# A change to a kernel

A Trainium2 kernel in Tile. Each change is traced through the code before it is run; then its result is given, and at the end why.

## The inputs

From the reference program:

~~~python
D_MODEL = 1024
BATCH = 1
SEQ = 1024
DEPTH = 1
D_MIX = D_MODEL
EPS = 1e-6
NEG = -1e30
FORCE = 1e6
F_FLOOR = 1e-30
NSA_HEADS = 8
NSA_KV_GROUPS = 2
NSA_HD = 64
CMP_LEN = 32
CMP_STRIDE = 16
CMP_HID = 256
SEL_BLOCK = 64
SEL_TOPK = 16
SEL_QBLOCK = 32
WINDOW = 512
WIN_QBLOCK = 128
HG_HEADS = 4
HG_DK = 128
HG_DV = 128
HG_CHUNK = 64
D_FF = 2752
NSA_WIDTH = NSA_HEADS * NSA_HD
HG_WIDTH = HG_HEADS * HG_DV
KV_W = NSA_KV_GROUPS * NSA_HD
IN_SIZES = (NSA_WIDTH, KV_W, KV_W, KV_W, KV_W, KV_W, KV_W, NSA_HEADS * 3,
            HG_HEADS * HG_DK, HG_HEADS * HG_DK, HG_WIDTH, HG_WIDTH)
IN_COLS = sum(IN_SIZES)
IN_SPLITS = tuple(int(v) for v in np.cumsum(IN_SIZES)[:-1])
kernel_name = "hymba_nsa_hgrn2_macaron_alibi"
_drawn_inputs = setup_inputs
def setup_inputs(seed: int = 0) -> dict:
    key = jax.random.key(seed)
    ks = jax.random.split(key, 20)
    nrm = lambda k, shape, s: jax.random.normal(k, shape, jnp.float32) * s
    gain = lambda k, shape: 1.0 + 0.02 * jax.random.normal(k, shape, jnp.float32)
    L = DEPTH
    return {
        "x": jax.random.normal(ks[0], (BATCH, SEQ, D_MODEL), jnp.float32),
        "ffn1_norm": gain(ks[1], (L, D_MODEL)),
        "ffn1_w_gu": nrm(ks[2], (L, D_MODEL, 2 * D_FF), D_MODEL ** -0.5),
        "ffn1_w_down": nrm(ks[3], (L, D_FF, D_MODEL), D_FF ** -0.5),
        "mix_norm": gain(ks[4], (L, D_MODEL)),
        "w_in": nrm(ks[5], (L, D_MODEL, IN_COLS), D_MODEL ** -0.5),
        "cmp_pos_k": nrm(ks[6], (L, CMP_LEN, NSA_HD), 0.02),
        "cmp_pos_v": nrm(ks[7], (L, CMP_LEN, NSA_HD), 0.02),
        "cmp_k_w1": nrm(ks[8], (L, CMP_LEN * NSA_HD, CMP_HID), (CMP_LEN * NSA_HD) ** -0.5),
        "cmp_k_w2": nrm(ks[9], (L, CMP_HID, NSA_HD), CMP_HID ** -0.5),
        "cmp_v_w1": nrm(ks[10], (L, CMP_LEN * NSA_HD, CMP_HID), (CMP_LEN * NSA_HD) ** -0.5),
        "cmp_v_w2": nrm(ks[11], (L, CMP_HID, NSA_HD), CMP_HID ** -0.5),
        "hgrn_lower_bound": nrm(ks[12], (L, HG_HEADS * HG_DK), 0.1),
        "hgrn_out_norm": gain(ks[13], (L, HG_DV)),
        "w_out": nrm(ks[14], (L, D_MIX, D_MODEL), D_MIX ** -0.5),
        "ffn2_norm": gain(ks[15], (L, D_MODEL)),
        "ffn2_w_gu": nrm(ks[16], (L, D_MODEL, 2 * D_FF), D_MODEL ** -0.5),
        "ffn2_w_down": nrm(ks[17], (L, D_FF, D_MODEL), D_FF ** -0.5),
        "final_norm": gain(ks[18], (D_MODEL,)),
    }
def setup_inputs(seed=0):
    import zlib
    import numpy as np
    out = dict(_drawn_inputs(seed))
    spreads = {}
    factors = {'ffn1_norm': 5.719,
     'mix_norm': 4.62,
     'cmp_pos_k': 200.0,
     'cmp_pos_v': 200.0,
     'hgrn_out_norm': 19.886,
     'ffn2_norm': 21.707,
     'final_norm': 24.589}
    for name, (base, spread) in spreads.items():
        noise = np.random.default_rng([zlib.crc32(name.encode()), seed]).standard_normal(out[name].shape)
        drawn = base * np.exp(spread * noise) if base else spread * noise
        out[name] = __import__('jax').numpy.asarray(drawn.astype(out[name].dtype))
    for name, factor in factors.items():
        out[name] = (out[name] * factor).astype(out[name].dtype)
    return out
~~~

## The kernel

This version passes the check below. Parts that the changes do not touch are left out, as marked.

~~~python
import math
from contextlib import ExitStack, contextmanager, nullcontext
from itertools import chain
import numpy as np
import concourse.bass as bass
import concourse.tile as tile
from concourse import mybir
F32 = mybir.dt.float32
F32R = mybir.dt.float32r
I32 = mybir.dt.int32
U8 = mybir.dt.uint8
BF = mybir.dt.bfloat16
AF = mybir.ActivationFunctionType
OP = mybir.AluOpType
PSUM = bass.MemoryType.PSUM
DRAM = bass.MemoryType.DRAM
S, D, FF = 1024, 1024, 2752
NT = S // 128
KT = D // 128
EPS = 1e-6
def gu_cols(j):
# ... lines 22 to 28 stand in the diff
WIN["hv"] = [(2328, 2840)]
WOUT = {c: [(c * 512, c * 512 + 512)] for c in range(2)}
TILED = {"ffn1_w_gu": GU, "w_in": WIN, "w_out": WOUT, "ffn2_w_gu": GU}
def il(x, d=None):
    if d is None:
        return x.rearrange("p (a b) -> p b a", a=2)
    return x.rearrange("p (t a b) -> p t b a", a=2, b=d)
def ev(b, d=None):
    if d is None:
        return b.rearrange("p (b a) -> p a b", a=2)
    return b.rearrange("p (t b a) -> p t a b", a=2, b=d)
def nat(x, d=None):
    if d is None:
        return x.rearrange("p (a b) -> p a b", a=2)
    return x.rearrange("p (t a b) -> p t a b", a=2, b=d)
# ... lines 44 to 50 left out
def tiled(w, spec):
    out = []
    for cols in spec.values():
# ... lines 54 to 56 left out
        out.append(t.reshape(KT, 128, -1).transpose(1, 0, 2).reshape(-1))
    return np.concatenate(out)
def layout(inputs):
# ... lines 60 to 63 left out
    a["gt"] = np.concatenate([a[k][0].reshape(KT, 128).T for k in ("ffn1_norm", "mix_norm", "ffn2_norm")], axis=1)
# ... lines 65 to 67 left out
class Net:
    def __init__(self, tc, ins, out):
        self.tc, self.nc, self.i, self.out = tc, tc.nc, ins, out
        self.n = self.turn = 0
        self.off = {k: offsets(spec) for k, spec in TILED.items()}
    def wsrc(self, name, key):
        o, n = self.off[name][key]
        return self.i[name][o:o + n * D].rearrange("(p k c) -> p k c", p=128, k=KT)
    def nm(self, s):
        self.n += 1
        return f"{s}_{self.n}"
# ... lines 79 to 91 left out
    def load_gains_t(self):
        self.gt = self.cp.tile([128, 4 * KT], F32, name="gt")
        self.nc.scalar.dma_start(out=self.gt[:, :3 * KT], in_=self.i["gt"])
    def banks(self, ctx, **tags):
        self.ps = ctx.enter_context(self.tc.tile_pool(name=self.nm("ps"), bufs=1, space=PSUM, reuse_waits="tile"))
        self.tags = tags
    def bank2(self):
        self.turn = 1 - self.turn
        return self.bank("ba"[self.turn])
# ... lines 101 to 115 left out
    def ordered(self):
        ins = self.nc.cur_bb.bb.instructions
        n = len(ins)
        yield
        E = mybir.EngineType
        assert self.nc.cur_bb.bb.instructions is ins
        last = {}
        for k, i in enumerate(ins):
            if i.engine in (E.Activation, E.Pool, E.DVE, E.SP, E.PE):
                if k >= n and i.engine in last:
                    self.tc.add_manual_dep(i, last[i.engine].name, mybir.DependencyInfo(
                        mybir.DependencyClass.NoSync, mybir.DependencyReason.DATA), reason="ordered")
                last[i.engine] = i
    def bank(self, tag="a"):
        return self.ps.tile([128, 512], F32, name=self.nm("b"), tag=tag, bufs=self.tags[tag])
# ... lines 131 to 138 left out
    def mm3(self, ps, wh, wl, xh, xl, first, last, skip=False):
        mm, xh, xl = self.nc.tensor.matmul, il(xh), il(xl)
        mm(ps, wh, xh, start=first, stop=False, skip_group_check=skip)
        mm(ps, wh, xl, start=False, stop=False, skip_group_check=skip)
        mm(ps, wl, xh, start=False, stop=last, skip_group_check=skip)
# ... lines 144 to 153 left out
    def square(self, pool, src, acc):
        n = src.shape[-1]
        junk = pool.tile([128, D], BF, name=self.nm("jk"), tag="jk", bufs=1)
        self.nc.scalar.activation(out=junk[:, :n], in_=src, func=AF.Square, scale=D ** -0.5, accum_out=acc)
    def squares(self, pools, xs):
        out = []
        for kt, x in enumerate(xs):
            p, tag = pools[kt // 4]
            t = p.tile([128, 512], F32, name=self.nm("sq"), tag=tag, bufs=4)
            self.nc.scalar.activation(out=t[:], in_=x[:], func=AF.Square, scale=D ** -0.5)
            out.append(t)
# ... lines 165 to 167 left out
        for kt, t in enumerate(sq):
# ... lines 169 to 171 left out
    def scale_rows(self, rows, out, y, which=range(4)):
        nc = self.nc
        for i in which:
            r = y[:, i:i + 1]
            if i % 2:
                nc.scalar.activation(out=out[i][:], in_=rows[i][:], func=AF.Copy, scale=r)
            else:
                nc.vector.tensor_scalar(out[i][:], rows[i][:], r, None, op0=OP.mult)
# ... lines 180 to 183 left out
    def turned(self, rows, kt, tag):
        b = self.bank(tag)
# ... lines 186 to 188 left out
    def norm_cols(self, xs, xh, xl, half, tag, gi):
        nc = self.nc
        for kt in range(KT):
            b = self.turned(xs, kt, tag)
            g = self.gt[:, gi * KT + kt:gi * KT + kt + 1]
            hi = xh[kt // 2][half][:, kt % 2, :]
            nc.scalar.activation(out=hi, in_=b[:], func=AF.Copy, scale=g)
            nc.vector.scalar_tensor_tensor(out=xl[kt // 2][half][:, kt % 2, :], in0=b[:], scalar=g,
                                           in1=hi.bitcast(F32), op0=OP.mult, op1=OP.subtract)
            yield
    def rms_scales(self, pool, cpool, b, hr):
        nc = self.nc
        v = pool.tile([128, 8], F32, name=self.nm("v8"), tag="v8", bufs=1)
        nc.vector.tensor_scalar(out=v[:, :4], in0=b[:, 0:4], scalar1=EPS, scalar2=None, op0=OP.add)
        y = self.rsqrt(pool, b, 8, 1, "rs8")
        nc.vector.tensor_tensor(out=v[:, :4], in0=v[:, :4], in1=y[:, :4], op=OP.mult)
        nc.vector.tensor_tensor(out=v[:, 4:], in0=v[:, :4], in1=y[:, 4:], op=OP.mult)
        nc.vector.tensor_scalar(hr, y[:, :4], 0.5, None, op0=OP.mult)
        dg = []
        for s in (v[:, 4:], y[:, :4]):
            d = cpool.tile([128, 4, 128], F32, name=self.nm("dg"), tag="ct", bufs=4)
            nc.vector.tensor_tensor(out=d[:], in0=self.ident[:, None, :].to_broadcast([128, 4, 128]),
                                    in1=s[:, :, None].to_broadcast([128, 4, 128]), op=OP.mult)
            dg.append(d)
        return dg
    def on_all(self, b, out, dg, ones):
        self.nc.tensor.matmul(b[:], ones, dg[:].rearrange("p i t -> p (i t)"), start=True, stop=True)
        self.nc.scalar.activation(out=out, in_=b[:], func=AF.Copy)
    def warm(self, p):
# ... lines 218 to 220 left out
        nc.scalar.activation(out=z[:, 514:515], in_=z[:, 512:513], func=AF.Exp)
        b = self.bank2()
        for _ in range(9):
# ... lines 224 to 226 left out
        for half in halves:
            for kp in kps:
                for hl in range(2):
                    t[hl][kp][half] = pool.tile([128, 2, 512], F32R, name=self.nm("xT"), tag="xT", bufs=16)
        return t
    def wtile(self, pool, name, key, todo=None, bufs=2, raws=None, share=False):
        nc, W = self.nc, self.WW
        src = self.wsrc(name, key)
# ... lines 235 to 240 stand in the diff
            k = slice(k0, k0 + m)
            r = raw[k0 // 4][:, k0 % 4:k0 % 4 + m, :n]
            nc.sync.dma_start(out=r, in_=src[:, k])
            self.split(h[:, k], l[:, k], r, *how)
        if todo is None:
            for kh in range(2):
                part(kh * 4, 4, *(("act", "pool") if share and kh else ()))
        else:
            todo += [part]
# ... lines 250 to 256 stand in the diff
            t = p.tile([128, 1024], F32R, name=self.nm("wo"), tag="fl", bufs=2)
            src = self.wsrc(name, key)[:, n * k:n * k + n]
            nc.sync.dma_start(out=t[:, :512].bitcast(F32).rearrange("p (k c) -> p k c", k=n), in_=src)
            return t
        t = load(*todo[0])
        for at, (name, key, n, k) in enumerate(todo):
            nxt = load(*todo[at + 1]) if at + 1 < len(todo) else None
            yield
            lo, hi = t[:, :512], t[:, 512:]
            with self.late():
# ... lines 267 to 273 stand in the diff
            t = nxt
    def wqtile(self, pool, i, bufs=1):
        h, l = (pool.tile([128, KT * self.WW], F32R, name=self.nm(t), tag=t, bufs=bufs)[:, :1024] for t in ("wh", "wl"))
        for k, w in ((1, h), (0, l)):
            self.nc.sync.dma_start(out=w.bitcast(F32).rearrange("p (b c) -> p b c", b=2), in_=self.wqs[i][:, k])
        return [t.rearrange("p (k c) -> p k c", k=KT) for t in (h, l)]
    def wpages(self, cq, tile):
        h, l = [], []
        for kp in range(4):
            for o, w in ((512, h), (0, l)):
                t = tile()
                o += cq % 2 * 256
                self.nc.sync.dma_start(out=t.bitcast(F32).rearrange("p (k c) -> p k c", k=2),
                                       in_=self.wo[:, cq // 2, 2 * kp:2 * kp + 2, o:o + 256])
                w += [t[:, :256], t[:, 256:]]
        return h, l
    def wrows(self, c, kts, tile):
        w = {}
        for kt in kts:
            w[kt] = [tile(), tile()]
            for t, o in zip(w[kt], (512, 0)):
                self.nc.sync.dma_start(out=t.bitcast(F32), in_=self.wo[:, c, kt, o:o + 512])
        return w
    def wq_tile(self):
        return self.qp.tile([128, 512], F32R, name=self.nm("wq"), tag="qa", bufs=16)[:]
    def gemm_fm(self, ps, w, c0, n, x, half):
        for _ in self.gemm_fm_steps(ps, w, c0, n, x, half):
            pass
    def gemm_fm_steps(self, ps, w, c0, n, x, half):
        for kt in range(KT):
            self.mm3(ps, w[0][kt][:, c0:c0 + n], w[1][kt][:, c0:c0 + n],
                     x[0][kt // 2][half][:, kt % 2, :], x[1][kt // 2][half][:, kt % 2, :],
                     kt == 0, kt == KT - 1)
            if kt % 4 == 3:
                yield
    def gemm_fm2(self, ps0, ps1, w, x, half):
        for kt in range(KT):
            for i, ps in enumerate((ps0, ps1)):
                c = slice(i * 128, i * 128 + 128)
                self.mm3(ps, w[0][kt][:, c], w[1][kt][:, c],
                         x[0][kt // 2][half][:, kt % 2, :], x[1][kt // 2][half][:, kt % 2, :],
                         kt == 0, kt == KT - 1)
# ... lines 316 to 318 left out
    def x_split(self, o, kt, src, scale=None):
        nc = self.nc
        hi, lo = (t[:, kt % 2, :] for t in self.XO[o][kt % 4 // 2])
        if scale is None:
            self.split(hi, lo, src, "act")
        else:
            nc.scalar.activation(out=hi, in_=src, func=AF.Copy, scale=scale)
            nc.vector.scalar_tensor_tensor(out=lo, in0=src, scalar=scale, in1=hi.bitcast(F32), op0=OP.mult, op1=OP.subtract)
    def x_sums(self, xa, xb, gain, rho):
        nc = self.nc
        tt = lambda o, a, b, op: nc.vector.tensor_tensor(out=o[:], in0=a[:], in1=b[:], op=op)
        for kt in range(4):
            tt(xb[kt], xb[kt], rho, OP.mult)
            tt(xa[kt], xb[kt], xa[kt], OP.subtract)
            self.x_split(3, kt, xa[kt][:], gain(kt))
        for kt in range(4, 8):
            tt(xb[kt], xb[kt], rho, OP.mult)
            self.x_split(2, kt, xb[kt][:], gain(kt))
        yield
        for kt in range(4):
            for x, k in ((xa, kt), (xb, kt + 4), (xa, kt + 4), (xb, kt)):
                nc.scalar.activation(out=x[k][:], in_=x[k][:], func=AF.Copy, scale=gain(k))
# ... lines 341 to 343 left out
        for kt in range(4):
            tt(xb[kt], xb[kt + 4], xb[kt], OP.subtract)
            self.x_split(5, kt, xb[kt][:])
        for kt in range(4):
# ... lines 348 to 351 left out
        for kt in range(KT):
# ... lines 353 to 359 left out
        for kt in range(KT):
# ... lines 361 to 369 left out
        for kt in range(4):
# ... lines 371 to 373 left out
        for kt in range(4):
            tt(t[kt + 4], t[kt], xa[kt], OP.subtract)
            self.x_split(5, kt, t[kt + 4])
        for kt in range(4):
# ... lines 378 to 381 left out
        h, l = (pool.tile([128, 4, 128], F32R, name=self.nm("wp"), tag="wp", bufs=16) for _ in range(2))
# ... lines 383 to 390 left out
    def up_simple(self, pool, ws, j, raw, k=slice(0, 4), o=0, tile=None):
# ... lines 392 to 394 left out
                w = ws[j, e, o] = tile() if tile else [pool.tile([128, 4, 128], F32R, name=self.nm("wp"), tag="wp", bufs=16) for _ in range(2)]
# ... lines 396 to 398 left out
        s = lambda: pool.tile([128, 4, 128], F32, name=self.nm("ws"), tag="ws", bufs=3)
# ... lines 400 to 414 left out
        for kt in range(4):
# ... lines 416 to 418 left out
    def up_out(self, H, j, half, g, u, R, n=128, dve=False):
# ... lines 420 to 532 left out
    def up_strassen(self, cpool, j, w, nxt, R, H, sums):
# ... lines 534 to 538 left out
        P, Q, T = (self.bank2() for _ in range(3))
# ... lines 540 to 570 left out
    def down(self, pool, pool2, name, H, h, scale, final, after=(), wide=None, tail=0):
# ... lines 572 to 574 left out
        def add(half, t, c, src):
# ... lines 576 to 586 left out
        for n, (an, bn) in enumerate(stages):
# ... lines 588 to 636 left out
            for t in range(4):
                for a in left:
                    products(t, *a)
                if n in (1, 4, 5, 6):
                    half, c = {1: (1, 0), 4: (0, 0), 5: (0, 1), 6: (1, 1)}[n]
                    add(half, t, c, ev(bs[t][:]))
                    if n == 6:
                        final(half * 4 + t, c)
                    else:
                        later.setdefault((n + 1, t // 2), []).append(lambda a=(half * 4 + t, c): final(*a))
    def gemm_tm(self, ps, w, n, x, tt):
        for _ in self.gemm_tm_steps(ps, w, n, x, tt):
            pass
    def gemm_tm_steps(self, ps, w, n, x, tt):
        half, c0 = tt // 4, (tt % 4) * 128
        for kt in range(KT):
# ... lines 653 to 658 left out
            mm(ps, xl, wh, start=False, stop=kt == KT - 1)
            if kt % 4 == 3:
                yield
    def lower_bound(self, lb):
# ... lines 663 to 665 left out
        nc.scalar.activation(out=self.lbe[:], in_=self.lbe[:], func=AF.Exp)
    def mixer_consts(self, tp):
# ... lines 668 to 677 left out
        nc.vector.tensor_tensor(out=xf, in0=xf, in1=up, op=OP.mult)
# ... lines 679 to 685 left out
        for l in range(5):
# ... lines 687 to 689 left out
            nc.vector.scalar_tensor_tensor(out=k, in0=xf, scalar=float(2 * m), in1=up,
                                           op0=OP.is_lt, op1=OP.mult)
            self.lev.append(k)
# ... lines 693 to 695 left out
        nc.vector.tensor_tensor(out=e[:], in0=e[:], in1=r[:], op=OP.mult)
# ... lines 697 to 699 left out
        nc.vector.tensor_scalar(self.lb1[:], self.lb[:], -1.0, 1.0, op0=OP.mult, op1=OP.add)
        self.onorm = c.tile([128, 1], F32, name="onorm")
        nc.sync.dma_start(out=self.onorm[:], in_=self.i["hgrn_out_norm"].rearrange("o d -> d o"))
    def hgrn_proj(self, p, wp, x, hh, u, w=None):
        nc = self.nc
        w = w or self.wtile(wp, "w_in", ("qf", hh))
        for half in range(2):
            t = u[half]
            b = self.bank()
            yield from self.gemm_fm_steps(b[:], w, 0, 128, x, half)
            q = t["q"] = p.tile([128, 512], F32, name=self.nm("q"), tag="qfk", bufs=12)
            nc.scalar.activation(out=nat(q[:]), in_=ev(b[:]), func=AF.Sigmoid)
            nc.vector.tensor_tensor(out=nat(q[:]), in0=ev(b[:]), in1=nat(q[:]), op=OP.mult)
            b = self.bank()
            yield from self.gemm_fm_steps(b[:], w, 128, 128, x, half)
            f = t["f"] = p.tile([128, 512], F32, name=self.nm("f"), tag="qfk", bufs=12)
            k = t["k"] = p.tile([128, 512], F32, name=self.nm("k"), tag="qfk", bufs=12)
            nc.scalar.activation(out=nat(f[:]), in_=ev(b[:]), func=AF.Sigmoid)
            nc.scalar.activation(out=nat(k[:]), in_=ev(b[:]), func=AF.Sigmoid, scale=-1.0)
# ... lines 719 to 733 stand in the diff
        w = []
        for k0 in (0, 4):
            hl = [wp.tile([128, KT * self.WW], F32R, name=self.nm(t), tag=t, bufs=2)[:, :2048].rearrange("p (k c) -> p k c", k=4)
                  for t in ("wh", "wl")]
            for k in (0, 2):
                r = wp.tile([128, 4, self.WW], F32, name=self.nm("wr"), tag="wr", bufs=2)[:].rearrange("p k c -> p (k c)")[:, :1024]
# ... lines 740 to 743 left out
        for half in range(2):
            bs = [self.bank() for _ in range(4)]
            for kt in range(KT):
                for t, b in enumerate(bs):
                    c = slice(t * 128, t * 128 + 128)
                    self.mm3(b[:], x[0][kt // 2][half][:, kt % 2, c], x[1][kt // 2][half][:, kt % 2, c], *w[kt], kt == 0, kt == KT - 1)
                    if kt == KT - 1:
                        v = p.tile([128, 512], F32, name=self.nm("v"), tag="vg", bufs=8)
                        nc.scalar.activation(out=nat(v[:]), in_=ev(b[:]), func=AF.Copy)
                        vs.append(v)
                yield
    def hgrn_unit(self, p, t, vs, hh, half, states, sh, mo):
# ... lines 756 to 761 left out
        def score(l):
            b, m = self.bank("b"), max(32, 1 << l)
# ... lines 764 to 777 left out
        nc.vector.tensor_tensor(out=q[:], in0=q[:], in1=f[:], op=OP.mult)
        nc.vector.tensor_tensor(out=B, in0=b, in1=self.id32[:, None, :].to_broadcast([128, 4, 32]), op=OP.mult)
        yield
        F, o = f[:], 0
        for l in range(7):
# ... lines 783 to 788 left out
            nc.vector.tensor_tensor(out=qv, in0=qv, in1=F2[:, :, 0:1].to_broadcast([128, n, m]), op=OP.mult)
            nc.vector.tensor_tensor(out=kv, in0=kv, in1=F2[:, :, 1:2].to_broadcast([128, n, m]), op=OP.mult)
            nc.vector.tensor_tensor(out=ft[:, o:o + n], in0=F2[:, :, 0], in1=F2[:, :, 1], op=OP.mult)
            if l < 5:
                nc.vector.copy_predicated(out=B, mask=self.lev[l][:, None, :].to_broadcast([128, 4, 32]), data=b)
            elif l == 5:
                for i in range(0, 128, 32):
                    nc.scalar.activation(out=A[i:i + 32, :, i:i + 32], in_=B[i:i + 32], func=AF.Copy)
                for i in (0, 64):
                    nc.scalar.activation(out=A[i:i + 32, :, i + 32:i + 64], in_=b[i:i + 32], func=AF.Copy)
            else:
                for i in range(2):
                    nc.scalar.activation(out=A[0:64, i::2, 64:128], in_=b[i * 64:i * 64 + 64], func=AF.Copy)
# ... lines 802 to 804 left out
        b = self.bank("b")
# ... lines 806 to 808 left out
        KTt = p.tile([128, 4, 128], F32, name=self.nm("KT"), tag="KT", bufs=2)
        nc.scalar.activation(out=KTt[:], in_=b[:].rearrange("p (c t) -> p c t", c=4), func=AF.Copy)
        yield
        nst = 4 if half == 0 else 3
        ub = self.bank("b")
        for c in range(nst):
            mm(ub[:, c * 128:c * 128 + 128], KTt[:, c, :], v[c], start=True, stop=True)
        for c in range(nst):
            ns = p.tile([128, 128], F32, name=self.nm("st"), tag="st", bufs=8)
            us = ub[:, c * 128:c * 128 + 128]
            if states[-1] is None:
                nc.vector.tensor_copy(out=ns[:], in_=us)
            else:
                nc.vector.scalar_tensor_tensor(out=ns[:], in0=states[-1][:], scalar=F[:, c:c + 1], in1=us,
                                               op0=OP.mult, op1=OP.add)
            states.append(ns)
        sts = states[half * 4:half * 4 + 4]
        yield
        ob = self.bank("b")
        for c in range(4):
            s = slice(c * 128, c * 128 + 128)
            mm(ob[:, s], A[:, c, :], v[c], start=True, stop=sts[c] is None)
            if sts[c] is not None:
# ... lines 832 to 840 left out
        if not half:
            sh["r"] = self.rsqrt(p, sh["ss"][:], 8, 128, "hr", pre=nc.gpsimd)
        r = sh["r"][:, half * 4:half * 4 + 4]
        for c in range(4):
            nc.scalar.activation(out=o4[:, c, :], in_=ob[:, c * 128:c * 128 + 128], func=AF.Copy, scale=r[:, c:c + 1])
        yield
# ... lines 847 to 853 stand in the diff
        raw += [mop.tile([128, 1024], F32, name=self.nm("cr"), tag="mo", bufs=4) for _ in range(2)]
        for half in range(2):
            for s, r in enumerate(raw):
                b = self.bank()
                self.gemm_fm(b[:], w, s * 128, 128, x, half)
                nc.scalar.activation(out=nat(r[:, half * 512:half * 512 + 512]), in_=ev(b[:]), func=AF.Copy)
            yield
    def compress(self, p, hg, sp, raw):
        nc = self.nc
        mm = nc.tensor.matmul
        pos = hg.tile([32, 128], F32, name="pos", tag="st", bufs=8)
        nc.sync.dma_start(out=pos[0:16, :], in_=self.i["cmp_pos_k"][0].rearrange("(i l) d -> i (l d)", l=2))
        nc.sync.dma_start(out=pos[16:32, :], in_=self.i["cmp_pos_v"][0].rearrange("(i l) d -> i (l d)", l=2))
        b = self.bank("b")
        nc.tensor.transpose(b[:, :32], pos[:], self.ident[:32, :32])
        posT = hg.tile([128, 32], F32, name="posT", tag="st", bufs=8)
# ... lines 870 to 874 left out
        nc.vector.tensor_scalar(self.kch[:, :, 63], self.ident[:, 0:2], 0.0, None, op0=OP.mult)
        nc.vector.tensor_scalar(self.kcl[:].rearrange("p g c -> p (g c)"), self.ident[:], 0.0, None, op0=OP.mult)
        def flat(s, fl):
            v = raw[s][:].rearrange("p (c l) -> p l c", l=16)
            for ih in range(2):
                fl.append(hg.tile([128, 1024], F32, name=self.nm("fl"), tag="fl", bufs=2)[:, :1008]
                          .rearrange("p (i g c) -> p i g c", i=8, g=2))
                for par in range(2):
                    for g in range(2):
# ... lines 884 to 886 left out
                        nc.vector.tensor_tensor(out=fl[ih][pb, :, g, :], in0=src,
                                                in1=pc[:, :, None].to_broadcast([64, 8, 63]), op=OP.add)
# ... lines 889 to 891 left out
        for n, _ in enumerate(fls[0]):
# ... lines 893 to 895 left out
        def load():
            s, i = loads.pop(0)
            w1 = self.i["cmp_v_w1" if s else "cmp_k_w1"][0].rearrange("(i p) c -> p i c", p=128)
            t = w1t[s, i] = p.tile([128, 2, 256], F32, name=self.nm("w1"), tag="kr", bufs=4)
            with self.late():
                nc.scalar.dma_start(out=t[:], in_=w1[:, i:i + 2, :])
        for _ in range(3):
            load()
        for s in range(2):
            w2 = self.i["cmp_v_w2" if s else "cmp_k_w2"][0].rearrange("(m p) c -> p m c", p=128)
            w2t = hg.tile([128, 2, 64], F32, name=self.nm("w2"), tag="st", bufs=8)
            nc.sync.dma_start(out=w2t[:], in_=w2)
            hb = [self.bank("b") for _ in range(2)]
# ... lines 909 to 918 left out
            hid = hg.tile([128, 2, 126], F32, name=self.nm("hid"), tag="A", bufs=2)
# ... lines 920 to 922 left out
            if s == 0:
                b = self.bank("b")
# ... lines 925 to 932 left out
            else:
                b = self.bank("b")
# ... lines 935 to 942 left out
    def att_proj_kv(self, p, wp, x):
        nc = self.nc
        w = self.wtile(wp, "w_in", "v")
        self.vhl = p.tile([128, 8, 4, 128], F32R, name="vhl", tag="vhl")
        self.gate = p.tile([128, 8, 24], F32, name="gate")
        for tt in range(8):
            b = self.bank()
            self.gemm_tm(b[:, :280], w, 280, x, tt)
            hi, lo = self.vhl[:, tt, :, :64], self.vhl[:, tt, :, 64:]
            src = b[:, :256].rearrange("p (s d) -> p s d", s=4)
            nc.scalar.activation(out=hi, in_=src, func=AF.Copy)
# ... lines 954 to 968 stand in the diff
            g, m = i // 2, i % 2
            w = wp(i)
            b = self.bank(tag if tag != "ba" else "ba"[m])
            for kt in range(KT):
                self.mm3(b[:], w[0][:, kt], w[1][:, kt], x[0][kt // 2][half][:, kt % 2, :], x[1][kt // 2][half][:, kt % 2, :],
                         kt == 0, kt == KT - 1)
                if kt < KT - 1:
                    yield
            for e in range(2):
                h = g * 4 + m * 2 + e
                sc = 2.0 ** (h - 2)
                t = p.tile([128, 512], F32R, name=self.nm("qa"), tag="qa", bufs=16)
                hi = nat(t[g * 64:g * 64 + 64, :])
                lo = nat(t[64 - g * 64:128 - g * 64, :])
                src = ev(b[e * 64:e * 64 + 64, :])
                nc.scalar.activation(out=hi, in_=src, func=AF.Copy, scale=sc)
# ... lines 985 to 991 stand in the diff
        nc.gpsimd.iota(d[:], pattern=[[1, 1024]], base=-896, channel_multiplier=-1,
                       allow_small_or_imprecise_dtypes=True)
        nc.gpsimd.affine_select(out=d[:], in_=d[:], pattern=[[-1, 1024]], base=896, channel_multiplier=1,
                                compare_op=OP.is_ge, fill=-1e30)
        self.dsel = d
# ... lines 997 to 1010 left out
        gv = self.gate[:, 0, :]
        nc.gpsimd.affine_select(out=gv.rearrange("p (h b) -> p h b", b=3)[:, :, 0], in_=gv.rearrange("p (h b) -> p h b", b=3)[:, :, 0],
                                pattern=[[0, 8]], base=-31, channel_multiplier=1, compare_op=OP.is_ge, fill=0.0)
    def att_kv(self, p, half, gs=(0, 1), pa=None):
# ... lines 1015 to 1018 left out
        for g in gs:
# ... lines 1020 to 1024 left out
            if half == 0:
                nc.scalar.activation(out=ka[:, ex], in_=self.kch[:, g, :].bitcast(F32), func=AF.Copy)
                nc.scalar.activation(out=kl[pb, ex], in_=self.kcl[pb, g, :].bitcast(F32), func=AF.Copy)
            for s in range(2):
                r = self.kraw[s][half][pb, :]
                nc.scalar.activation(out=ka[pb, at[s]], in_=r, func=AF.Copy)
                if half:
                    nc.scalar.activation(out=ka[other, at[s]], in_=r, func=AF.Copy)
# ... lines 1033 to 1035 left out
    def att_soft(self, p, g, qb, hh):
# ... lines 1037 to 1040 left out
        qa = self.QA[h, qb // 4]
        qc = slice((qb % 4) * 128, (qb % 4) * 128 + 128)
        if qb >= 4:
# ... lines 1044 to 1053 left out
        lo = max(0, qb - 4)
        wc = (qb + 1 - lo) * 128
        cmp = P2[:, wc:wc + 64]
        def prod(ka, kl, turn=False):
            b = self.bank()[:, :ka.shape[1]]
            if turn:
                ka, kl = il(ka), il(kl)
            mm(b, qa[:, qc], ka, start=True, stop=False)
            mm(b, qa[:, qc], kl, start=False, stop=True)
            return b
        def red(b, dst, tab, br, j, turn=False):
            out = st[:, br:br + 1] if j == 0 else st[:, 9 + br:10 + br]
            if turn:
                dst, b, tab = nat(dst), ev(b), nat(tab)
            nc.vector.tensor_tensor_reduce(out=dst, in0=b, in1=tab, op0=OP.add, op1=OP.min, scale=-slope,
# ... lines 1069 to 1071 left out
        for br, s in ((2, 1), (1, 0)):
            k0 = 0 if s == 0 else lo
            j = 0
            for half in range(2):
# ... lines 1076 to 1082 left out
                turn = not pre and not post
# ... lines 1084 to 1115 left out
        before, self.rng = (self.rng,), rng
# ... lines 1117 to 1175 left out
def body(ctx, tc, ins, out):
    nc = tc.nc
    net = Net(tc, ins, out)
    net.consts(ctx)
    net.WW = 280
    x = ins["x"][0]
    hspill = ctx.enter_context(tc.tile_pool(name="spill", bufs=1, space=DRAM)).tile([S, D], F32, name="hspill")
# ... lines 1183 to 1191 left out
    net.xbufs, net.XO = {id(xp): 16}, {}
    spill = ctx.enter_context(tc.tile_pool(name="hid", bufs=1, space=DRAM))
# ... lines 1194 to 1203 left out
    net.xbufs[id(xq)] = 12
# ... lines 1205 to 1207 left out
    with cs:
# ... lines 1209 to 1223 left out
        js, ws, P = range(3), {}, {}
# ... lines 1225 to 1235 left out
            w = ws[j, e, o] = tile() if tile else [wu.tile([128, 4, 128], F32R, name=net.nm("wp"), tag="wp", bufs=16) for _ in range(2)]
# ... lines 1237 to 1305 left out
    wp = pool(cw, "wp1", "right")
# ... lines 1307 to 1311 left out
    Y, after = {}, {}
# ... lines 1313 to 1330 left out
    def third():
        for k in ("c", ("qf", 0)):
            Y["part", k] = []
            Y["w", k] = net.wtile(wp, "w_in", k, Y["part", k])
# ... lines 1335 to 1341 left out
    after[6, 3] = first
    after[6, 4] = lambda: scaled(0, 1)
    after[6, 5] = lambda: scaled(2, 3)
    for m, n in zip(range(7, 11), (2, 2, 2, 2)):
        after[6, m] = lambda n=n: cols(n)
    after[2, 9] = third
# ... lines 1348 to 1351 left out
    X = Y["x"]
    rows = net.normed(np_, h[4:], sq[1])
    cd.close()
    mohg = {}
    if True:
        mop = pool(cm, "mo")
        steps = net.compress_in(mop, Y["w", "c"], X, Y.setdefault("c", []))
        next(steps)
        for _ in net.norm_cols(rows, X[0], X[1], 1, "b", 1):
            pass
        next(steps)
        cf.close()
        sp = pool(cm, "small")
        ap_ = net.ap = pool(cm, "att")
        with cw:
# ... lines 1367 to 1373 stand in the diff
                    dense = net.hgrn_proj(hg, wp, X, hh, u, Y.get(("w", ("qf", hh)))) if hh < 4 else net.att_proj_kv(ap_, wp, X)
                    if hh == 0:
                        dense = chain(dense, net.hgrn_values(hg, wp, X, vs))
# ... lines 1377 to 1383 stand in the diff
                            for _ in tail:
                                pass
                        n += hh > 0
                        if n % 2:
                            next(pages, None)
                    tail = steps
                    if hh:
                        for _ in gate:
# ... lines 1392 to 1395 left out
                    for _ in dense:
                        pass
                    if hh < 4:
                        if hh % 2 == 0:
                            for half in range(2):
                                mohg[hh // 2, half] = mop.tile([128, 2, 512], F32, name=f"mohg{hh}{half}", tag="mo", bufs=4)
                        states, sh = [None], {}
                        steps = zip(*[net.hgrn_unit(hg, u[half], vs, hh, half, states, sh, mohg[hh // 2, half][:, hh % 2, :])
                                      for half in range(2)])
                for _ in pages:
                    pass
            cq_, ck, ca, cv = (ExitStack() for _ in range(4))
            qp = net.qp = pool(cq_, "q")
# ... lines 1409 to 1412 left out
            wf = pool(ck, "wf")
            wq = {i: net.wqtile(wp, i, 2) for i in range(2)}
            dense = net.att_proj_q(qp, wq.get, X, 0, "ba", (0, 1))
            next(dense)
            net.att_kv(kp0, 0)
            wq[2] = net.wqtile(wf, 2)
            for _ in dense:
                pass
        wp = pool(cv, "wq", "right")
# ... lines 1422 to 1434 stand in the diff
            for hl in range(2):
                M[hl][kp][half] = t[hl][kp][half]
        pv = old = None
        raw = {}
        for half in range(2):
            for qb in range(4 * half, 4 * half + 4):
                for g in range(2):
                    if qb == 3 and g:
                        for _ in dense:
# ... lines 1444 to 1446 left out
                        net.att_kv(kp1, 1, (0,), wf)
                    if qb == 4 and g:
                        net.att_kv(kp1, 1, (1,), wf)
                    Ps = []
                    for hh in range(4):
                        *P, rest = net.att_soft(sp2, g, qb, hh)
# ... lines 1453 to 1460 stand in the diff
                                next(pv, None)
                            if hh == 3:
                                next(pv, None)
                        rest()
                    old = pv
                    if (g, half) not in raw:
                        if half == 0:
                            m_tiles(g, 0)
                        elif g == 0:
                            for i in range(2):
                                m_tiles(2 + i, 0)
                                net.split(M[0][2 + i][0][:], M[1][2 + i][0][:], mohg[i, 0][:])
                            dense = net.wout(sp2, M, 0, hspill)
                        raw[g, half] = half and mop.tile([128, 2, 512], F32, name=f"ao{g}", tag="mo", bufs=4)
                    pv = net.att_pv(sp2, g, qb, Ps, raw[g, half], None if half else [M[hl][g][0] for hl in range(2)])
        for _ in old:
            pass
        for _ in dense:
            pass
        w = [net.wrows(0, range(4, 8), net.wq_tile), None]
        for _ in pv:
# ... lines 1482 to 1492 left out
    for kp in (2, 3):
        net.split(M[0][kp][1][:], M[1][kp][1][:], mohg[kp - 2, 1][:], "act")
# ... lines 1495 to 1505 left out
    ws, raws = {}, {}
    wt = lambda: wu.tile([128, 4, 128], F32R, name=net.nm("wp"), tag="wp", bufs=16)[:].rearrange("p a b -> p (a b)")
    w[0].update(net.wrows(0, range(4), wt))
    for c in range(2):
        bs = [net.bank("ab"[c]) for _ in range(4)]
        for n, kt in enumerate((4, 5, 6, 7, 0, 1, 2, 3)):
# ... lines 1512 to 1515 left out
            if (c, n) == (1, 4):
# ... lines 1517 to 1519 left out
                for o in range(2):
                    net.up_simple(wu, ws, 0, raws[0], o=o)
            for i in range(4):
                x = [M[k][kt // 2][1][:, kt % 2, i * 128:i * 128 + 128] for k in range(2)]
                net.mm3(bs[i][:], *x, *w[c][kt], n == 0, n == KT - 1)
            if (c, n) == (0, 3):
# ... lines 1526 to 1531 left out
                xa, xb = ([xf.tile([128, 512], F32, name=net.nm("xs"), tag="xs", bufs=16)[:] for _ in range(KT)] for _ in range(2))
# ... lines 1533 to 1549 left out
    P = {(j, e): ct.tile([128, 512], F32, name=net.nm("pp"), tag="ct", bufs=4)[:] for j in js for e in range(2)}
# ... lines 1551 to 1560 left out
        net.up_simple(wu, ws, 1, raws[1], o=o)
# ... lines 1562 to 1565 left out
    for _ in range(4):
        next(cols)
    next(plain)
    for _ in range(4):
# ... lines 1570 to 1572 left out
    net.xbufs[id(xq)] = 12
# ... lines 1574 to 1595 left out
    after, pend, Z = {}, [], {}
# ... lines 1597 to 1659 left out
~~~

## The check

Each version is built for the chip and then run in the instruction-level simulator with its race detector on. The run must end, and the outputs must be finite and agree with the reference within bounds. A version can fail by a data race, a semaphore race, a deadlock, NaN or inf, wrong values, a read of memory that it has not written, or a refusal by the build. The simulator fills memory that was never written with NaN and refuses most reads of bytes that still belong to an earlier tile. Tile gives a tile its slot at its first write; tiles of one tag take their slots in the order in which the code first writes them, while other ready work may be reordered; a deadlock over slots is found when the kernel is built.

## Change 1, to the kernel above

~~~diff
--- before.py
+++ after.py
@@ -22,7 +22,7 @@
     n = min(128, FF - j * 128)
     return [(j * 128, j * 128 + n), (FF + j * 128, FF + j * 128 + n)]
 GU = {j: gu_cols(j) for j in range(22)}
-WIN = {"c": [(512, 768)], "v": [(896, 1024), (1152, 1304)], "k": [(768, 896), (1024, 1152)]}
+WIN = {"c": [(512, 768)], "v": [(896, 1024), (1152, 1304)], ("k", 0): [(768, 896)], ("k", 1): [(1024, 1152)]}
 WIN.update({("q", i): [(i * 128, i * 128 + 128)] for i in range(4)})
 WIN.update({("qf", i): [(1304 + 128 * i, 1432 + 128 * i), (1816 + 128 * i, 1944 + 128 * i)] for i in range(4)})
 WIN.update({("g", i): [(2840 + 128 * i, 2968 + 128 * i)] for i in range(4)})
@@ -235,6 +235,7 @@
         n = src.shape[2]
         h, l = (pool.tile([128, KT * W], F32R, name=self.nm(t), tag=t, bufs=bufs)[:, :KT * n]
                 .rearrange("p (k c) -> p k c", k=KT) for t in ("wh", "wl"))
+        self.whole = [t.rearrange("p k c -> p (k c)") for t in (h, l)]
         raws, V, tag, nr = raws or (pool, W, "wr", 2)
         raw = [raws.tile([128, 4, V], F32, name=self.nm("wr"), tag=tag, bufs=nr) for _ in range(2)]
         def part(k0, m, *how):
@@ -250,7 +251,7 @@
         return [[t[:, kt] for kt in range(KT)] for t in (h, l)]
     def presplit(self, p, spill):
         nc = self.nc
-        self.wo, self.wqs = spill.tile([128, 2, 8, 1024], F32, name="wo", tag="wo"), {}
+        self.wo = spill.tile([128, 2, 8, 1024], F32, name="wo", tag="wo")
         todo = [("w_in", ("q", i), 4, k) for i in range(4) for k in range(2)]
         todo += [("w_out", c, 1, k) for c in range(2) for k in range(8)]
         def load(name, key, n, k):
@@ -267,7 +268,7 @@
                 self.split(hi, lo, lo.bitcast(F32), "act")
             if n == 4:
                 if k == 0:
-                    self.wqs[key[1]] = spill.tile([128, 2, 2, 512], F32, name=self.nm("ws"), tag="wqs", bufs=4)
+                    self.wqs[key[1]] = spill.tile([128, 2, 2, 512], F32, name=self.nm("ws"), tag="wqs", bufs=8)
                 nc.sync.dma_start(out=self.wqs[key[1]][:, :, k, :], in_=t[:].bitcast(F32).rearrange("p (a c) -> p a c", a=2))
             else:
                 nc.sync.dma_start(out=self.wo[:, key, k, :], in_=t[:].bitcast(F32))
@@ -719,15 +720,33 @@
             nc.vector.tensor_scalar(f[:], f[:], self.lb1[:, hh:hh + 1], self.lb[:, hh:hh + 1], op0=OP.mult, op1=OP.add)
             nc.vector.tensor_scalar(f[:], f[:], 1e-30, None, op0=OP.max)
             nc.vector.tensor_scalar(k[:], k[:], self.lb1[:, hh:hh + 1], None, op0=OP.mult)
-    def hgrn_gate(self, wp, x, hh, u):
+    def hgrn_gate(self, wp, x, hh, u, spill):
         nc = self.nc
         w = self.wtile(wp, "w_in", ("g", hh))
-        for half in range(2):
-            b = self.bank()
-            yield from self.gemm_fm_steps(b[:], w, 0, 128, x, half)
-            g = u[half]["k"]
-            nc.scalar.activation(out=nat(g[:]), in_=ev(b[:]), func=AF.Sigmoid)
-            nc.vector.tensor_tensor(out=nat(g[:]), in0=ev(b[:]), in1=nat(g[:]), op=OP.mult)
+        t = self.wqs["g", hh] = spill.tile([128, 2, 2, 512], F32, name=self.nm("ws"), tag="wqs", bufs=8)
+        for k in range(2):
+            nc.sync.dma_start(out=t[:, k].rearrange("p a c -> p (a c)"), in_=self.whole[1 - k].bitcast(F32))
+        b = self.bank()
+        yield from self.gemm_fm_steps(b[:], w, 0, 128, x, 0)
+        g = u[0]["k"]
+        nc.scalar.activation(out=nat(g[:]), in_=ev(b[:]), func=AF.Sigmoid)
+        nc.vector.tensor_tensor(out=nat(g[:]), in0=ev(b[:]), in1=nat(g[:]), op=OP.mult)
+    def late_gates(self, p, ws, x, mos):
+        nc = self.nc
+        for hh in range(4):
+            w, b = ws(hh), self.bank("w")
+            for kt in range(KT):
+                self.mm3(b[:], w[0][:, kt], w[1][:, kt], x[0][kt // 2][1][:, kt % 2, :], x[1][kt // 2][1][:, kt % 2, :],
+                         kt == 0, kt == KT - 1)
+                if kt < KT - 1:
+                    yield
+            e = p.tile([128, 512], F32, name=self.nm("ge"), tag="qa", bufs=16)
+            mo = mos[hh // 2][:, hh % 2, :]
+            nc.scalar.activation(out=nat(e[:]), in_=ev(b[:]), func=AF.Exp, scale=-1.0)
+            nc.vector.tensor_tensor(out=nat(mo), in0=ev(b[:]), in1=nat(mo), op=OP.mult)
+            nc.gpsimd.tensor_scalar(out=e[:], in0=e[:], scalar1=1.0, scalar2=-1.0, op0=OP.add, op1=OP.pow)
+            nc.gpsimd.tensor_tensor(out=mo, in0=mo, in1=e[:], op=OP.mult)
+            yield True
     def hgrn_values(self, p, wp, x, vs):
         nc = self.nc
         src = self.wsrc("w_in", "hv")
@@ -847,7 +866,10 @@
         b = self.bank("b")
         for c in range(4):
             nc.tensor.transpose(b[:, c * 128:c * 128 + 128], o4[:, c, :], self.ident[:])
-        nc.vector.scalar_tensor_tensor(out=mo, in0=b[:], scalar=self.onorm[:, 0:1], in1=k[:], op0=OP.mult, op1=OP.mult)
+        if half:
+            nc.scalar.activation(out=mo, in_=b[:], func=AF.Copy, scale=self.onorm[:, 0:1])
+        else:
+            nc.vector.scalar_tensor_tensor(out=mo, in0=b[:], scalar=self.onorm[:, 0:1], in1=k[:], op0=OP.mult, op1=OP.mult)
         yield
     def compress_in(self, mop, w, x, raw):
         nc = self.nc
@@ -954,15 +976,12 @@
             nc.vector.tensor_tensor(out=lo, in0=src, in1=hi.bitcast(F32), op=OP.subtract)
             nc.scalar.activation(out=self.gate[:, tt, :], in_=b[:, 256:280], func=AF.Sigmoid)
             yield
-        w = self.wtile(wp, "w_in", "k")
-        self.kraw = [[None, None], [None, None]]
-        for s in range(2):
-            for half in range(2):
-                b = self.bank()
-                yield from self.gemm_fm_steps(b[:], w, s * 128, 128, x, half)
-                r = p.tile([128, 512], F32, name=self.nm("kr"), tag="kr", bufs=4)
-                nc.scalar.activation(out=nat(r[:]), in_=ev(b[:]), func=AF.Copy)
-                self.kraw[s][half] = r
+    def att_proj_k(self, p, wp, x, s, half):
+        w, b = self.wtile(wp, "w_in", ("k", s)), self.bank()
+        yield from self.gemm_fm_steps(b[:], w, 0, 128, x, half)
+        r = p.tile([128, 512], F32, name=self.nm("kr"), tag="kr", bufs=4)
+        self.nc.scalar.activation(out=nat(r[:]), in_=ev(b[:]), func=AF.Copy)
+        self.kraw[s][half] = r
     def att_proj_q(self, p, wp, x, half, tag, tiles=range(4)):
         nc = self.nc
         for i in tiles:
@@ -985,7 +1004,7 @@
                 nc.vector.scalar_tensor_tensor(out=lo, in0=src, scalar=sc, in1=hi.bitcast(F32),
                                                op0=OP.mult, op1=OP.subtract)
                 self.QA[h, half] = t
-            yield
+            yield True
     def att_tables(self, p):
         nc = self.nc
         d = self.cp.tile([128, 1024], F32, name="dsel", tag="gb")
@@ -1367,7 +1386,8 @@
             with ExitStack() as ch:
                 hg = pool(ch, "hg")
                 steps = net.compress(ap_, hg, sp, Y["c"])
-                pages, n = net.presplit(hg, spill), 0
+                net.kraw = [[None, None], [None, None]]
+                pages, n, net.wqs = net.presplit(hg, spill), 0, {}
                 vs, u, tail = [], None, iter(())
                 for hh in range(5):
                     before, u = u, [{}, {}]
@@ -1377,7 +1397,8 @@
                         next(dense)
                         next(dense)
                     else:
-                        gate = net.hgrn_gate(wp, X, hh - 1, before)
+                        gate = chain(net.hgrn_gate(wp, X, hh - 1, before, spill),
+                                     net.att_proj_k(ap_, wp, X, (hh - 1) // 2, (hh - 1) % 2))
                     for i, _ in zip(range(12 if hh else 99), steps):
                         next(gate if hh and i > 7 else dense, None)
                         if i == 1:
@@ -1422,13 +1443,17 @@
         sp2 = pool(ca, "soft")
         banks(a=4, b=2, o=1, w=1)
         wq[3] = net.wqtile(wp, 3)
-        def turn(half, i):
-            w, n = wq[i], {(0, 3): 0, (1, 0): 1, (1, 1): 2}.get((half, i))
-            if n is not None:
-                wq[n] = net.wqtile((wf, wp)[n % 2], n)
+        seq = [None, ("g", 0), ("g", 1), ("g", 2), ("g", 3), 3, 0, 1, 2]
+        def turn(i):
+            w = wq[i]
+            if seq:
+                n = seq.pop(0)
+                if n is not None:
+                    wq[n] = net.wqtile((wf, wp)[len(seq) % 2], n)
             return w
-        dense = chain(net.att_proj_q(qp, lambda i: turn(0, i), X, 0, "b", (2, 3)),
-                      net.att_proj_q(qp, lambda i: turn(1, i), X, 1, "w", (3, 0, 1, 2)))
+        dense = chain(net.att_proj_q(qp, turn, X, 0, "b", (2, 3)),
+                      net.late_gates(qp, lambda hh: turn(("g", hh)), X, [mohg[i, 1] for i in range(2)]),
+                      net.att_proj_q(qp, turn, X, 1, "w", (3, 0, 1, 2)))
         M = [[[None, None] for _ in range(4)] for _ in range(2)]
         def m_tiles(kp, half):
             t = net.xt_tiles(xp, (half,), (kp,))
@@ -1453,8 +1478,9 @@
                         Ps.append(P)
                         for _ in old or ():
                             pass
-                        for _ in range(1 + (qb == 0) * (3 - g)):
-                            next(dense, None)
+                        for _ in range(1 if half else (4, 2, 2, 3, 3, 3, 3, 3)[qb * 2 + g]):
+                            if next(dense, None):
+                                break
                         if pv and hh:
                             next(pv, None)
                             if hh == 1:
~~~

### Trace

1. The diff, hunk by hunk:
 - `WIN` splits key "k" into `("k", 0)` and `("k", 1)`, 128 columns each.
 - `wtile` stores `self.whole`, flat views of its `wh` and `wl` tiles.
 - `presplit` no longer creates `wqs`; the DRAM tag `wqs` goes from 4 to 8 bufs.
 - `hgrn_gate` does half 0 only and writes its split weights to DRAM. `late_gates` is new: bank tag `w`, tag `qa`, `mohg[i, 1]`.
 - The last step of `hgrn_unit` writes `mo` ungated for half 1.
 - The K projection becomes `att_proj_k`, tag `kr`; `att_proj_q` yields True after a tile.
 - `body` creates `kraw` and `wqs`, chains K behind the gate, replaces `turn` with `seq`, and changes the pacing.

2. Do the new keys address the right weights? `TILED`, `self.off` and the host function `tiled` all walk this one spec. The old block had K columns 768..896, then 1024..1152, selected by `s * 128`. `("k", s)` selects the same columns from offset 0. Same values.

3. Does the saved page match its reader? With n=128 each whole view is [128, 1024]. `t[:, k]` receives `self.whole[1 - k]`: k=0 gets l, k=1 gets h. `wqtile` reads `((1, h), (0, l))`. The match is exact. `self.whole` is read right after the `wtile` call, with no yield between, so no other `wtile` can replace it. With `todo` absent, both `part` calls have already issued their splits, so both tiles have writers before the DMA. The DMA is fp32 to fp32 through a bitcast, hence no cast on the SP queue, where the Trainium skill's DMA page forbids one.

4. Do DRAM tiles or names fail? `net.wqs = {}` runs before the first gate step. `presplit` is a generator that only adds to it. Four q tiles and four g tiles make eight, with no reuse.

5. Does an extra `wtile` close a cycle over two `wh`/`wl` slots? For hh≥1, trips i=0..7 advance dense. `hgrn_proj` has 2×2×2=8 yields, so its eighth next passes its last matmul. `att_proj_kv` has eight tt yields, also all issued. Gate then runs for i=8..11, K behind it. When K asks for a slot, neither earlier tile has a reader still to be issued. Banks: the old gate took two of tag a, the new chain takes one plus one. The chain still yields 2+2=4 times, and half 0's gate is written on its third next as before.

6. Is every `kraw` entry made, and are its slots free? hh=1,2,3,4 give (s, half) = (0,0), (0,1), (1,0), (1,1). The dictionary-like list is created before the loop. `kr` has four bufs in `ap_`, which `compress` uses for w1 tiles of the same 2 KiB per partition. `compress` is run to its end at hh=0, where the loop allows 99 trips, before K first writes at hh=1. Four remaining tiles fit four slots.

7. Does half 1 keep its value? Old: b·onorm·z·sigmoid(z). New: `mo` = b·onorm, then times z, then times (1+exp(-z))^-1. The products agree. Both sides use `nat`/`ev` for the PSUM order, and the Pool operations use plain order on fully written `e` and `mo`. z has a spread near 4.6, so exp(-z) around 25 stays near 1e11, finite in fp32. GpSimd touches SBUF only. VectorE has one PSUM input. Power with an immediate on Pool is arithmetic whose acceptance the Trainium skill does not state; no printed line contradicts it.

8. Is gating finished before `mohg[i, 1]` is consumed? `if qb == 3 and g:` drains dense. The half-1 splits come after the attention loops. The last write by `hgrn_unit` must precede the closing of pool `hg`; lines 1392 to 1395 are left out, but all late gates start after that block.

9. Pacing: is QA[4..7, 0] ready for g=1 at qb=0? Tile i=2 takes 8 nexts, i=3 another 8. The first entry gives 4 per head and four heads: 16, with True falling on the 8th and 16th. Both are done exactly before g=1. Next, gate 0 takes 4×2=8 nexts, gate 1 the next 8, gate 2 takes 3+3+2, then gate 3 begins. By qb=2, g=0 it ends and q tile 3 of half 1 starts. The drain at qb=3, g=1 completes the rest.

10. Weight rotation, one buffer in `wf` and one in `wp`. `wq[2]` is in `wf`, `wq[3]` in `wp`. `turn(2)` pops None, leaving 8. `turn(3)` pops ("g", 0), leaving 7, odd: `wp`. That is the slot of `wq[3]`, whose matmuls are issued afterwards. Do they wait on each other? The new DMA waits for the release of `wq[3]`, which depends on all its readers. Those matmuls need the earlier `wq[3]` load, X and a bank of tag b; none needs the new page. A blocked first write leaves other ready work free, so PE advances and the slot is freed. It costs prefetch overlap only. The `w = wq[i]` binding is taken first, so the right tile is read.

11. Remaining turns: g0 reads `wp`, loads g1 in `wf` (6 left); g1 loads g2 in `wp` (5); g2 loads g3 in `wf` (4); g3 loads 3 in `wp` (3); 3 loads 0 in `wf` (2); 0 loads 1 in `wp` (1); 1 loads 2 in `wf` (0); 2 finds seq empty. Each of these targets a tile whose readers are already issued.

12. Tag `qa`: 8 half-0 tiles, 4 `e`, 8 half-1 tiles make 20 for 16 slots. The 17th takes a freed slot; an `e` is finished after its Pool multiply, which depends on no later q tile. Bank `w` has one buffer; each gate's Exp and multiply empty it before the next accumulation starts, and Tile orders the two engines on that bank. X half 1 is still intact, since its tiles are released only after all their readers.

13. Weighing: no wrong index, missing writer or slot cycle was found. The riskiest access is the load of g0 into the slot of `wq[3]`; its wait is met by matmuls that do not depend on it. Left-out ordering lines and Pool power are the residual risk. The forecast is a pass.

Verdict before the run: it passes the check (chance of passing: 77 in 100).

### Result

The version was refused by the build.

~~~text
AssertionError: tensor_scalar on nc.gpsimd: op0=add and op1=pow must each be one of bypass, add, subtract, mult, max, min, is_equal, is_gt, is_ge, is_le, is_lt, the Pool engine's TENSOR_SCALAR op set (neuron-cc: NCC_IXCG966 "Instruction engine check failed (Pool)"; a bit-vector op pair is a Vector-engine-only form there, NCC_IBIR766). not_equal and the bit-vector ops run on nc.vector.tensor_scalar; divide, pow, mod and abs_max on neither engine's tensor_scalar
  line 1683, in kernel: body(ctx, tc, ins, out)
  line 1482, in body: if next(dense, None):
  line 747, in late_gates: nc.gpsimd.tensor_scalar(out=e[:], in0=e[:], scalar1=1.0, scalar2=-1.0, op0=OP.add, op1=OP.pow)
~~~

## Trying a fix

The build refuses `nc.gpsimd.tensor_scalar` in `late_gates`: of its operators, `op0=add` is in the Pool set that the message lists, while `op1=pow` is not. The message adds that pow is on neither engine's `tensor_scalar`, so moving the whole call to VectorE would fail too. The change brought the line in: it computes (1 + exp(-z))^-1 from `e` after the ScalarE `Exp`. Steps 7 and 13 left Pool power as a risk. The call raises on the first late gate, before anything later in `body` is built. This repair supplies the reciprocal by a supported instruction: the add stays on Pool, and VectorE's `reciprocal` inverts `e` in place. The `Exp` form and the final Pool multiply remain. No other printed line uses pow.

~~~diff
--- before.py
+++ after.py
@@ -745,5 +745,6 @@
             nc.scalar.activation(out=nat(e[:]), in_=ev(b[:]), func=AF.Exp, scale=-1.0)
             nc.vector.tensor_tensor(out=nat(mo), in0=ev(b[:]), in1=nat(mo), op=OP.mult)
-            nc.gpsimd.tensor_scalar(out=e[:], in0=e[:], scalar1=1.0, scalar2=-1.0, op0=OP.add, op1=OP.pow)
+            nc.gpsimd.tensor_scalar(out=e[:], in0=e[:], scalar1=1.0, scalar2=None, op0=OP.add)
+            nc.vector.reciprocal(e[:], e[:])
             nc.gpsimd.tensor_tensor(out=mo, in0=mo, in1=e[:], op=OP.mult)
             yield True
~~~

The only operator outside the Pool set is gone, and 1 + exp(-z) is at least 1 and finite, so its reciprocal is finite. No tile, bank or slot is added; Tile orders Pool, VectorE and Pool on the same `e`. The build stopped at the first gate, so later code is untested: the load of `("g", 0)` into the slot of `wq[3]` before that tile's matmuls are issued is the main hidden risk. A pass is still likelier. Chance of passing: 77 in 100.

The patched version passed the check.

The run confirms that the Pool add and the VectorE `reciprocal` build and give values within bounds; the patched version was not run on a chip. The patch cures the refusal and keeps the whole change. It gives up only the one-instruction form: each late gate now has one more VectorE instruction, between two on Pool. The forecast's hidden risk, the load of `("g", 0)` into the slot of `wq[3]`, did not become a fault. No other printed place needs the same mend.

## Why change 1 failed

The deciding rule comes from the message: each operation of a `tensor_scalar` on Pool must be in that engine's set, and both operations count, so an allowed first one does not excuse the second.

Before the change these lines had no such demand: `hgrn_gate` took the factor for both halves from `func=AF.Sigmoid` on ScalarE and multiplied on VectorE.

By the printed pacing, the two q tiles take 16 advances of `dense`. Gate 0 gives seven plain yields, so its eighth advance, at qb=0, g=1, hh=3, reaches the refused call. Slots, semaphores and values play no part.

On a chip. The build refuses this version, so no program exists and nothing reaches a chip.

The trace in hindsight. Step 7 met the right line and closed it wrongly, with "no printed line contradicts it". It took silence as permission, although `OP.pow` in a `tensor_scalar` on Pool was a new demand that needed positive support: the other printed `tensor_scalar` calls use mult, add and max. Step 13 kept it only as "residual risk", behind the slot question.

These counts hold on recount: 16 advances for two q tiles, 8 per gate, and the `seq` parities. Step 12's 20 `qa` tiles are those of the half-0 q tiles, the gates and the half-1 q tiles; it leaves out later tiles of the same tag, among them the eight that `net.wrows(0, range(4, 8), net.wq_tile)` takes after `dense` is drained. This has no effect on the finding. Step 10's load of gate 0 into the slot of `wq[3]` also stands in the patched version, which passed, so it is no fault under this check.

To carry over. When a change adds a `tensor_scalar` on `nc.gpsimd`, check every operation it names, `op0` and `op1` alike, against the Pool engine's TENSOR_SCALAR set; `OP.pow` is outside it, and finding nothing that contradicts an operator does not close the question.
